# A change to a kernel

A Trainium2 kernel in Tile. Each change is traced through the code before it is run; then its result is given, and at the end why.

## The inputs

From the reference program:

~~~python
D_MODEL = 2048
BATCH = 1
SEQ = 512
DEPTH = 2
HEAD_DIM = 128
N_HEADS_NA = 6
N_HEADS_DIL = 6
N_HEADS_MEM = 4
W_NA = N_HEADS_NA * HEAD_DIM
W_DIL = N_HEADS_DIL * HEAD_DIM
W_MEM = N_HEADS_MEM * HEAD_DIM
MIX_WIDTH = W_NA + W_DIL + W_MEM
IN_SPLITS = (W_NA,) * 4 + (W_DIL,) * 4 + (W_MEM,) * 2
IN_COLS = sum(IN_SPLITS)
N_MEM = 256
GRID_W = 64
NA_WIN_ROWS = 8
NA_WIN_COLS = 16
NA_QCOL_BLOCK = 16
NA_KCOL_BLOCK = 32
DIL_CONFIGS = ((128, 1), (512, 4), (2048, 16))
ROPE_THETA = 10000.0
EPS = 1e-6
NEG = -1e30
SCALE = HEAD_DIM ** -0.5
kernel_name = "hybrid_natten_dilated_memory_encoder"
_drawn_inputs = setup_inputs
def setup_inputs(seed: int = 0) -> dict:
    key = jax.random.key(seed)
    ks = jax.random.split(key, 10)
    f32 = jnp.float32
    x = jax.random.normal(ks[0], (BATCH, SEQ, D_MODEL), f32)
    mem = jax.random.normal(ks[1], (BATCH, N_MEM, D_MODEL), f32)
    norm_g = 1.0 + 0.02 * jax.random.normal(ks[2], (DEPTH, D_MODEL), f32)
    w_in = jax.random.normal(ks[3], (DEPTH, D_MODEL, IN_COLS), f32) * D_MODEL ** -0.5
    na_rpb = 0.02 * jax.random.normal(ks[4], (DEPTH, N_HEADS_NA, 2 * NA_WIN_ROWS - 1, 2 * NA_WIN_COLS - 1), f32)
    mem_norm_g = 1.0 + 0.02 * jax.random.normal(ks[5], (D_MODEL,), f32)
    w_mem_kv = jax.random.normal(ks[6], (DEPTH, D_MODEL, 2 * W_MEM), f32) * D_MODEL ** -0.5
    w_out = jax.random.normal(ks[7], (DEPTH, MIX_WIDTH, D_MODEL), f32) * MIX_WIDTH ** -0.5
    final_g = 1.0 + 0.02 * jax.random.normal(ks[8], (D_MODEL,), f32)
    return {"x": x, "mem": mem, "norm_g": norm_g, "w_in": w_in, "na_rpb": na_rpb,
            "mem_norm_g": mem_norm_g, "w_mem_kv": w_mem_kv, "w_out": w_out, "final_g": final_g}
def setup_inputs(seed=0):
    import zlib
    import numpy as np
    out = dict(_drawn_inputs(seed))
    spreads = {}
    factors = {'norm_g': 8.0, 'na_rpb': 8.0, 'mem_norm_g': 8.0, 'final_g': 2.864}
    for name, (base, spread) in spreads.items():
        noise = np.random.default_rng([zlib.crc32(name.encode()), seed]).standard_normal(out[name].shape)
        drawn = base * np.exp(spread * noise) if base else spread * noise
        out[name] = __import__('jax').numpy.asarray(drawn.astype(out[name].dtype))
    for name, factor in factors.items():
        out[name] = (out[name] * factor).astype(out[name].dtype)
    return out
~~~

## The kernel

This version passes the check below.

~~~python
import math
from contextlib import ExitStack
import concourse.bass as bass
import concourse.tile as tile
from concourse import mybir
from concourse.masks import make_identity
from concourse._compat import with_exitstack
F32 = mybir.dt.float32
F32R = mybir.dt.float32r
I32 = mybir.dt.int32
BF16 = mybir.dt.bfloat16
AF = mybir.ActivationFunctionType
ALU = mybir.AluOpType
AX = mybir.AxisListType
PSUM = bass.MemoryType.PSUM
DRAM = bass.MemoryType.DRAM
P = 128
T = 512
D = 2048
KO = D // P
NL = 2
H_NA, H_DL, H_M = 6, 6, 4
NMEM = 256
SCALE = P ** -0.5
EPS = 1e-6
NEG = -1e30
W_HALF = 1024
AHEAD = 3
W_BUFS = 4
U_BUFS = 62
LAST = 2
NA_TIMES = (5.0, 1.3, 2.5)
DIL_TIMES = (7.0, 1.3, 3.0)
MEM_TIMES = (4.0, 0.7, 3.0)
FIRST_LOADS = (1, 3, 2, 2, 2, 2, 2, 2)
SEQ = (
    [("v", 0)]
    + [(s, h) for h in range(2) for s in ("naq", "nak")]
    + [("mk", h) for h in range(H_M)]
    + [("mv", 0)]
    + [("mq", h) for h in range(H_M)]
    + [(s, h) for h in range(2, 4) for s in ("naq", "nak")]
    + [("v", 1)]
    + [(s, h) for h in range(4, 6) for s in ("naq", "nak")]
    + [(s, h) for h in range(2) for s in ("dlq", "dlk")]
    + [("v", 2)]
    + [(s, h) for h in range(2, 6) for s in ("dlq", "dlk")]
    + [("g", j) for j in range(16)]
    + [("o", j) for j in range(16)]
)
MIX = [("m", h) for h in range(H_M)] + [("na", h) for h in range(H_NA)] + [("dl", h) for h in range(H_DL)]
NA_KB = [(0, 2), (0, 3), (1, 4), (2, 4)]
NA_OFF = [384, 0, 0, 640]
@with_exitstack
def hybrid_kernel(ctx: ExitStack, tc: tile.TileContext, xT, memT, gains, rpbw, wts, cs_tab, dil_tab, na_tab, outT):
    nc = tc.nc
    cpool = ctx.enter_context(tc.tile_pool(name="cpool", bufs=1))
    sb = ctx.enter_context(tc.tile_pool(name="sb", bufs=2))
    ps = ctx.enter_context(tc.tile_pool(name="ps", bufs=1, space=PSUM))
    dpool = ctx.enter_context(tc.tile_pool(name="dpool", bufs=1, space=DRAM))
    uid = [0]
    def nm(s):
        uid[0] += 1
        return f"{s}_{uid[0]}"
    def f32t(tag, bufs, n=T):
        return sb.tile([P, n], F32, tag=tag, bufs=bufs, name=nm(tag))
    def f32rt(tag, bufs, n=T):
        return sb.tile([P, n], F32R, tag=tag, bufs=bufs, name=nm(tag))
    def u32():
        return f32t("u", U_BUFS)
    def u32r():
        return f32rt("u", U_BUFS)
    def tmp(n=T):
        return sb.tile([P, T], F32, tag="tmp", bufs=4, name=nm("tmp"))[:, :n]
    def acc_bank():
        return ps.tile([P, T], F32, tag="acc", bufs=4, name=nm("acc"))
    def sc_bank():
        return ps.tile([P, T], F32, tag="sc", bufs=3, name=nm("sc"))
    def stat():
        return sb.tile([P, 1], F32, tag="stat", bufs=24, name=nm("stat"))
    ident = cpool.tile([P, P], F32, tag="ident", name="ident")
    make_identity(nc, ident)
    ones = cpool.tile([P, P], F32, tag="ones", name="ones")
    nc.gpsimd.memset(ones, 1.0)
    g_sb = cpool.tile([P, 4 * KO], F32, tag="g_sb", name="g_sb")
    nc.sync.dma_start(out=g_sb, in_=gains)
    dil_sb = cpool.tile([P, 7 * P], F32, tag="dil_sb", name="dil_sb")
    namask = cpool.tile([P, 7 * P], F32, tag="namask", name="namask")
    rope_c = cpool.tile([P, T], F32, tag="rope_c", name="rope_c")
    rope_s = cpool.tile([P, T], F32, tag="rope_s", name="rope_s")
    rstd = cpool.tile([P, T], F32, tag="rstd", name="rstd")
    rstd_tok = cpool.tile([P, 4], F32, tag="rstd_tok", name="rstd_tok")
    rstd_m = cpool.tile([P, NMEM], F32, tag="rstd_m", name="rstd_m")
    rstd_mtok = cpool.tile([P, 2], F32, tag="rstd_mtok", name="rstd_mtok")
    ssq = cpool.tile([P, T], F32, tag="ssq", name="ssq")
    xs = dpool.tile([KO, P, T], F32, tag="xs", name="xs")
    stream = []
    for layer in range(NL):
        at = 0
        for key in SEQ:
            tiles = 4 if key[0] in ("v", "mv") else 1
            if layer + 1 < NL or key not in [("o", j) for j in range(KO - LAST, KO)]:
                stream += [(layer, key, at + i // 2, i % 2) for i in range(2 * tiles)]
            at += tiles
    ready = []
    used = [0]
    first_loads = []
    def load_half(layer, at, half, pieces=1):
        raw, hi, lo = f32t("wr", W_BUFS, W_HALF), f32rt("wh", W_BUFS, W_HALF), f32rt("wl", W_BUFS, W_HALF)
        n = W_HALF // pieces
        for c in range(0, W_HALF, n):
            nc.sync.dma_start(out=raw[:, c:c + n], in_=wts[layer, at, :, half * W_HALF + c:half * W_HALF + c + n])
            split(raw[:, c:c + n], hi[:, c:c + n], lo[:, c:c + n])
        return hi, lo
    def next_half(layer, key):
        n = used[0]
        assert stream[n][:2] == (layer, key)
        while len(ready) < min(n + 1 + AHEAD, len(stream)):
            m = len(ready)
            if m < len(FIRST_LOADS):
                for _ in range(FIRST_LOADS[m]):
                    first_loads.pop(0)()
            ready.append(load_half(stream[m][0], stream[m][2], stream[m][3], 2 if m == 0 else 1))
        used[0] += 1
        w, ready[n] = ready[n], None
        return w
    def split(x, hi, lo):
        nc.scalar.copy(hi, x)
        nc.vector.tensor_tensor(lo, x, hi.bitcast(F32), ALU.subtract)
        return hi, lo
    def split_scaled(x, g, hi, lo):
        nc.scalar.activation(hi, x, AF.Copy, scale=g)
        nc.vector.scalar_tensor_tensor(lo, x, g, hi.bitcast(F32), ALU.mult, ALU.subtract)
        return hi, lo
    clock = [0.0]
    steps = []
    def pump():
        while steps and steps[0][0] <= clock[0]:
            steps.pop(0)[1]()
    def flush():
        while steps:
            steps.pop(0)[1]()
    def mm3(out, a, b, start, stop):
        nc.tensor.matmul(out, lhsT=a[0], rhs=b[0], start=start, stop=False)
        nc.tensor.matmul(out, lhsT=a[0], rhs=b[1], start=False, stop=False)
        nc.tensor.matmul(out, lhsT=a[1], rhs=b[0], start=False, stop=stop)
        clock[0] += 3 * out.shape[-1] / 2400.0
    def gemm_t(l, key, act, n=T):
        acc = acc_bank()
        for half in range(2):
            hi, lo = next_half(l, key)
            for k8 in range(8):
                ko = half * 8 + k8
                sl = slice(k8 * P, (k8 + 1) * P)
                mm3(acc[:, :n], (hi[:, sl], lo[:, sl]), act[ko], ko == 0, ko == KO - 1)
                pump()
        return acc
    def gemm_v(l, key, act, ntok, hook=None):
        accs = [acc_bank() for _ in range(ntok)]
        for q in range(8):
            hi, lo = next_half(l, key)
            if hook is not None:
                hook(q)
            for t in range(ntok):
                ts = slice(t * P, (t + 1) * P)
                for kk in range(2):
                    ko = 2 * q + kk
                    sl = slice(kk * 512, (kk + 1) * 512)
                    mm3(accs[t], (act[ko][0][:, ts], act[ko][1][:, ts]), (hi[:, sl], lo[:, sl]),
                        ko == 0, ko == KO - 1)
                    pump()
        return accs
    def add_square(src, first, n=T, acc=None):
        acc = ssq if acc is None else acc
        if first:
            nc.scalar.activation(acc[:, :n], src, AF.Square)
        else:
            sq = tmp(n)
            nc.scalar.activation(sq, src, AF.Square)
            nc.vector.tensor_tensor(acc[:, :n], acc[:, :n], sq, ALU.add)
    def rsqrt(out, src_ps, n):
        a = sb.tile([P, 4], F32, tag="rs", bufs=4, name=nm("rs"))[:, :n]
        nc.vector.tensor_scalar(a, src_ps, 1.0 / D, EPS, ALU.mult, ALU.add)
        u = sb.tile([P, 4], F32, tag="rs", bufs=4, name=nm("rs"))[:, :n]
        nc.vector.tensor_single_scalar(u.bitcast(I32), a.bitcast(I32), 1, op=ALU.logical_shift_right)
        nc.vector.tensor_scalar(out.bitcast(I32), u.bitcast(I32), -1.0, 1597463007.0, ALU.mult, ALU.add)
        for _ in range(3):
            nc.vector.tensor_tensor(u, out, out, ALU.mult)
            nc.vector.scalar_tensor_tensor(u, u, -0.5, a, ALU.mult, ALU.mult)
            nc.vector.scalar_tensor_tensor(out, u, 1.5, out, ALU.add, ALU.mult)
    def rms_scales(bc, tok, n, *accs):
        nt = n // P
        pt = sc_bank()
        for t in range(nt):
            for i, acc in enumerate(accs):
                nc.tensor.matmul(pt[:, t:t + 1], lhsT=acc[:, t * P:(t + 1) * P], rhs=ones[:, 0:1],
                                 start=i == 0, stop=i == len(accs) - 1)
        rsqrt(tok, pt[:, :nt], nt)
        pb = sc_bank()
        for t in range(nt):
            dg = sb.tile([P, P], F32, tag="dg", bufs=2, name=nm("dg"))
            nc.vector.tensor_scalar(dg, ident, tok[:, t:t + 1], None, ALU.mult)
            nc.tensor.matmul(pb[:, t * P:(t + 1) * P], lhsT=ones, rhs=dg, start=True, stop=True)
        if bc is not None:
            nc.scalar.copy(bc, pb[:, :n])
        return pb
    def attend(q, score, v, order, first, gap, wait):
        out = u32()
        probs, pts, bank = {}, {}, []
        def scores(qt):
            probs[qt] = score(qt)
        def transposes(n):
            tr = sc_bank()
            qs = order[n][1]
            w = len(qs) * P
            for i, (qt, col) in enumerate(qs):
                nc.tensor.transpose(tr[:, i * P:(i + 1) * P], probs[qt][:, col:col + P], ident)
            clock[0] += len(qs) * 0.107
            pts[n] = split(tr[:, :w], f32rt("pth", 2)[:, :w], f32rt("ptl", 2)[:, :w])
        def values(n):
            kt, qs = order[n]
            if n == 0:
                bank.append(ps.tile([P, T], F32, tag="pv", bufs=1, name=nm("pv")))
            c0 = qs[0][0] * P
            mm3(bank[0][:, c0:c0 + len(qs) * P], v[kt], pts.pop(n), n == 0, n == len(order) - 1)
            if n == len(order) - 1:
                nc.scalar.copy(out, bank[0])
        at = clock[0] + first
        for qt in range(4):
            steps.append((at, lambda qt=qt: scores(qt)))
            at += gap
        at += wait
        for n in range(len(order) + 1):
            if n < len(order):
                steps.append((at, lambda n=n: transposes(n)))
            if n > 0:
                steps.append((at, lambda n=n - 1: values(n)))
            at += 2 * gap
        steps.sort(key=lambda s: s[0])
        return out
    def softmax(s, w, neg_max, scale, src):
        l = stat()
        nc.scalar.activation(s[:, :w], src, AF.Exp, bias=neg_max, scale=scale, accum_out=l)
        r = stat()
        nc.vector.reciprocal(r, l)
        nc.vector.tensor_scalar(s[:, :w], s[:, :w], r, None, ALU.mult)
        return s
    def biased_scores(q, k, qt, k0, k1, bias):
        w = k1 - k0
        sc = sc_bank()
        qs = slice(qt * P, (qt + 1) * P)
        mm3(sc[:, :w], (q[0][:, qs], q[1][:, qs]), (k[0][:, k0:k1], k[1][:, k0:k1]), True, True)
        s = f32t("p", 4)
        neg_max = stat()
        nc.vector.tensor_tensor_reduce(out=s[:, :w], in0=sc[:, :w], in1=bias, scale=-1.0, scalar=3e38,
                                       op0=ALU.add, op1=ALU.min, accum_out=neg_max)
        return softmax(s, w, neg_max, -1.0, s[:, :w])
    def na_head(l, h, q, k, v):
        e = sb.tile([P, 384], F32, tag="e", bufs=2, name=nm("e"))
        nc.sync.dma_start(out=e, in_=rpbw[l, h])
        nab = sb.tile([P, 7 * P], F32, tag="nab", bufs=1, name=nm("nab"))
        ev = e.rearrange("p (r u c) -> p u r c", r=8, u=3)
        def score(cb):
            if cb == 0:
                for off, b0, nb in ((0, 0, 3), (384, 1, 2), (640, 0, 2)):
                    o = nab[:, off:off + nb * P].rearrange("p (u r c) -> p u r c", u=nb, r=8)
                    m = namask[:, off:off + nb * P].rearrange("p (u r c) -> p u r c", u=nb, r=8)
                    nc.gpsimd.tensor_tensor(o, ev[:, b0:b0 + nb], m, ALU.add)
            k0, k1 = NA_KB[cb]
            w = (k1 - k0) * P
            return biased_scores(q, k, cb, k0 * P, k1 * P, nab[:, NA_OFF[cb]:NA_OFF[cb] + w])
        order = []
        for kt in (0, 3, 1, 2):
            order.append((kt, [(cb, (kt - NA_KB[cb][0]) * P) for cb in range(4) if NA_KB[cb][0] <= kt < NA_KB[cb][1]]))
        return attend(q, score, v, order, *NA_TIMES)
    def dil_head(q, k, v):
        def score(qt):
            return biased_scores(q, k, qt, 0, T, dil_sb[:, (3 - qt) * P:(7 - qt) * P])
        return attend(q, score, v, [(kt, [(qt, kt * P) for qt in range(4)]) for kt in range(4)], *DIL_TIMES)
    def mem_head(q, mk, v):
        def score(qt):
            sc = sc_bank()
            qs = slice(qt * P, (qt + 1) * P)
            mm3(sc[:, :NMEM], (q[0][:, qs], q[1][:, qs]), mk, True, True)
            neg_max = stat()
            nc.vector.tensor_reduce(neg_max, sc[:, :NMEM], AX.X, ALU.max, negate=True)
            return softmax(f32t("p", 4), NMEM, neg_max, 1.0, sc[:, :NMEM])
        return attend(q, score, v, [(kt, [(qt, kt * P) for qt in range(4)]) for kt in range(2)], *MEM_TIMES)
    def act_tile(l, ko, x):
        return split_scaled(x, g_sb[:, l * KO + ko:l * KO + ko + 1], u32r(), u32r())
    xraw = []
    def load_x():
        x = f32t("p", 4)
        nc.sync.dma_start(out=x, in_=xT[len(xraw)])
        xraw.append(x)
    first_loads += [load_x] * KO
    act = []
    for l in range(NL):
        mem = []
        macc = sb.tile([P, NMEM], F32, tag="e", bufs=2, name=nm("macc")) if l == 0 else None
        def memory_tile():
            raw = u32()
            k2 = len(mem) // 2
            nc.sync.dma_start(out=raw.rearrange("p (k n) -> p k n", k=2),
                              in_=memT[2 * k2:2 * k2 + 2].rearrange("k p n -> p k n"))
            hi, lo = u32r(), u32r()
            for i in range(2):
                ko, c = 2 * k2 + i, slice(i * NMEM, (i + 1) * NMEM)
                mem.append(split_scaled(raw[:, c], g_sb[:, 2 * KO + ko:2 * KO + ko + 1], hi[:, c], lo[:, c]))
                if l == 0:
                    add_square(raw[:, c], ko == 0, NMEM, macc)
        def beside_first(q):
            if l == 0:
                for ko in range(len(act), min(2 * q + 4, KO)):
                    x = xraw[ko]
                    act.append(act_tile(0, ko, x))
                    add_square(x, ko == 0)
            if q == (6 if l == 0 else 1):
                rms_scales(rstd, rstd_tok, T, ssq)
        def qk_tile(key, scale):
            acc = gemm_t(l, key, act)
            t = u32()
            nc.vector.scalar_tensor_tensor(t, acc, scale, rstd, ALU.mult, ALU.mult)
            return split(t, u32r(), u32r())
        def rope_tile(key, scale):
            acc = gemm_t(l, key, act)
            t, u = u32(), tmp()
            nc.vector.scalar_tensor_tensor(t, acc, scale, rope_c, ALU.mult, ALU.mult)
            nc.vector.scalar_tensor_tensor(u[64:], acc[:64], scale, rope_s[:64], ALU.mult, ALU.mult)
            nc.vector.scalar_tensor_tensor(u[:64], acc[64:], scale, rope_s[64:], ALU.mult, ALU.mult)
            nc.vector.tensor_tensor(t, t, u, ALU.add)
            return split(t, u32r(), u32r())
        def v_split(accs, scales):
            out = []
            for t, acc in enumerate(accs):
                out.append(split_scaled(acc, scales[:, t:t + 1], u32r(), u32r()))
            return out
        def head_v(v, i):
            return [(hi[:, i * P:(i + 1) * P], lo[:, i * P:(i + 1) * P]) for hi, lo in v]
        def memory_heads():
            if l == 0:
                rms_scales(rstd_m, rstd_mtok, NMEM, macc)
            mk = []
            for h in range(H_M):
                if h % 2 == 0:
                    hi, lo = u32r(), u32r()
                t = tmp(NMEM)
                c = slice((h % 2) * NMEM, (h % 2 + 1) * NMEM)
                acc = gemm_t(l, ("mk", h), mem, NMEM)
                nc.vector.tensor_tensor(t, acc[:, :NMEM], rstd_m, ALU.mult)
                mk.append(split(t, hi[:, c], lo[:, c]))
            mv = v_split(gemm_v(l, ("mv", 0), mem, 2), rstd_mtok)
            for h in range(H_M):
                o["m", h] = mem_head(qk_tile(("mq", h), SCALE), mk[h], head_v(mv, h))
        o = {}
        for n in range(H_NA + H_DL):
            if n % 4 == 0:
                v = v_split(gemm_v(l, ("v", n // 4), act, 4, beside_first if n == 0 else None), rstd_tok)
                if n == 0:
                    if l == 0:
                        nc.sync.dma_start(out=namask, in_=na_tab)
                        nc.sync.dma_start(out=dil_sb, in_=dil_tab)
                    nc.sync.dma_start(out=rope_c, in_=cs_tab[0])
                    nc.sync.dma_start(out=rope_s, in_=cs_tab[1])
                    nc.gpsimd.tensor_tensor(rope_c, rope_c, rstd, ALU.mult)
                    nc.gpsimd.tensor_tensor(rope_s, rope_s, rstd, ALU.mult)
            if n == 2:
                memory_heads()
            if n < H_NA:
                q = qk_tile(("naq", n), SCALE)
                k = qk_tile(("nak", n), 1.0)
                for _ in range(4 if n < 2 else 0):
                    memory_tile()
                o["na", n] = na_head(l, n, q, k, head_v(v, n % 4))
            else:
                q = rope_tile(("dlq", n - H_NA), SCALE)
                k = rope_tile(("dlk", n - H_NA), 1.0)
                o["dl", n - H_NA] = dil_head(q, k, head_v(v, n % 4))
        mix = []
        for j, head in enumerate(MIX):
            acc = gemm_t(l, ("g", j), act)
            z, e = tmp(), tmp()
            nc.vector.tensor_tensor(z, acc, rstd, ALU.mult)
            nc.scalar.activation(e, z, AF.Exp, scale=-1.0)
            nc.vector.tensor_scalar(e, e, 1.0, None, ALU.add)
            nc.vector.reciprocal(e, e)
            y = o[head]
            nc.vector.tensor_tensor(y, y, z, ALU.mult)
            nc.vector.tensor_tensor(y, y, e, ALU.mult)
            mix.append(split(y, u32r(), u32r()))
        assert not steps
        act = []
        out = []
        for j in range(KO if l + 1 < NL else KO - LAST):
            old = f32t("p", 4)
            nc.sync.dma_start(out=old, in_=xT[j] if l == 0 else xs[j])
            acc = gemm_t(l, ("o", j), mix)
            x = u32()
            nc.vector.tensor_tensor(x, acc, old, ALU.add)
            add_square(x, j == 0)
            if l + 1 < NL:
                nc.sync.dma_start(out=xs[j], in_=x)
                act.append(act_tile(l + 1, j, x))
            else:
                nc.scalar.activation(x, x, AF.Copy, scale=g_sb[:, 3 * KO + j:3 * KO + j + 1])
                out.append(x)
    cols = range(KO - LAST, KO)
    olds, ws = [], []
    for j in cols:
        old = f32t("p", 4)
        nc.sync.dma_start(out=old, in_=xs[j])
        olds.append(old)
        ws.append([])
        for c in range(4):
            raw = u32()
            nc.sync.dma_start(out=raw, in_=wts[NL - 1, 80 - KO + j, :, c * T:(c + 1) * T])
            ws[-1].append(split(raw, u32r(), u32r()))
        out.append(u32())
    n = T // 2
    spans = [slice(0, n), slice(n, T)]
    squares = [[ssq[:, ts]] for ts in spans]
    def project(half, i):
        ts, j = spans[half], cols[i]
        acc = acc_bank()
        for ko in range(KO):
            w, sl = ws[i][ko // 4], slice(ko % 4 * P, (ko % 4 + 1) * P)
            mm3(acc[:, :n], (w[0][:, sl], w[1][:, sl]), (mix[ko][0][:, ts], mix[ko][1][:, ts]), ko == 0, ko == KO - 1)
        x = out[j][:, ts]
        nc.vector.tensor_tensor(x, acc[:, :n], olds[i][:, ts], ALU.add)
        sq = tmp(n)
        nc.scalar.activation(sq, x, AF.Square)
        squares[half].append(sq)
        nc.scalar.activation(x, x, AF.Copy, scale=g_sb[:, 3 * KO + j:3 * KO + j + 1])
    def scales(half):
        return rms_scales(None, rstd_tok[:, 2 * half:2 * half + 2], n, *squares[half])
    def finish(half, bc):
        ts = spans[half]
        for j, x in enumerate(out):
            nc.vector.tensor_tensor(x[:, ts], x[:, ts], bc[:, :n], ALU.mult)
            queue = nc.sync if j % 2 == 0 else nc.scalar
            queue.dma_start(out=outT[j][:, ts], in_=x[:, ts])
    project(0, 0)
    project(0, 1)
    project(1, 0)
    bc = scales(0)
    project(1, 1)
    finish(0, bc)
    finish(1, scales(1))
ROWS, GRID_W, CB = 8, 64, 16
def _tables(np):
    tok = np.arange(T).reshape(ROWS, 4, CB).transpose(1, 0, 2).reshape(T)
    half = P // 2
    inv = np.power(np.float32(10000.0), -np.arange(half, dtype=np.float32) / np.float32(half)).astype(np.float32)
    ang = tok.astype(np.float32)[None, :] * inv[:, None]
    cos, sin = np.cos(ang).astype(np.float32), np.sin(ang).astype(np.float32)
    cs = np.stack([np.concatenate([cos, cos]), np.concatenate([sin, -sin])])
    r, c = np.divmod(np.arange(P), CB)
    dlt = ((r[None, None] - r[:, None, None]) * GRID_W + (np.arange(7)[None, :, None] - 3) * CB
           + c[None, None] - c[:, None, None])
    n = (np.abs(dlt) <= 64).astype(int) + ((dlt % 4 == 0) & (np.abs(dlt) <= 256)) + (dlt % 16 == 0)
    dil = np.array([NEG, 0.0, math.log(2.0), math.log(3.0)], np.float32)[n].reshape(P, 7 * P)
    na = []
    for cb, blocks in ((1, (0, 1, 2)), (0, (0, 1)), (3, (2, 3))):
        col = cb * CB + c
        start = np.clip(col - CB // 2, 0, GRID_W - CB)
        for kb in blocks:
            kc = kb * CB + c
            ok = (kc[None] >= start[:, None]) & (kc[None] < start[:, None] + CB)
            na.append(np.where(ok, 0.0, NEG).astype(np.float32))
    return tok, cs, dil, np.concatenate(na, axis=1)
def _layout(np, i):
    tok, cs, dil, na = _tables(np)
    w_in, w_kv, w_out = (np.asarray(i[k], np.float32) for k in ("w_in", "w_mem_kv", "w_out"))
    start = {}
    at = 0
    for name, width in zip(("naq", "nak", "nav", "nag", "dlq", "dlk", "dlv", "dlg", "mq", "mg"),
                           (768,) * 8 + (512,) * 2):
        start[name] = at
        at += width
    wts = np.empty((NL, 80, P, D), np.float32)
    for l in range(NL):
        at = 0
        vcols = np.concatenate([w_in[l][:, start["nav"]:start["nav"] + 768],
                                w_in[l][:, start["dlv"]:start["dlv"] + 768]], axis=1)
        rows = np.concatenate([np.arange(P) + {"m": 12, "na": 0, "dl": 6}[s] * P + h * P for s, h in MIX])
        for s, j in SEQ:
            if s in ("v", "mv"):
                a = w_kv[l][:, 512:] if s == "mv" else vcols[:, j * 512:(j + 1) * 512]
                wts[l, at:at + 4] = a.reshape(4, 4, P, 512).transpose(0, 2, 1, 3).reshape(4, P, D)
                at += 4
                continue
            if s == "mk":
                a = w_kv[l][:, j * P:(j + 1) * P]
            elif s == "o":
                a = w_out[l][rows, j * P:(j + 1) * P]
            elif s == "g":
                head, h = MIX[j]
                c0 = start[head + "g"] + h * P if head != "m" else start["mg"] + h * P
                a = w_in[l][:, c0:c0 + P]
            else:
                a = w_in[l][:, start[s] + j * P:start[s] + (j + 1) * P]
            wts[l, at] = a.reshape(KO, P, P).transpose(1, 0, 2).reshape(P, D)
            at += 1
    gains = np.concatenate([np.asarray(g, np.float32).reshape(KO, P).T for g in
                            (i["norm_g"][0], i["norm_g"][1], i["mem_norm_g"], i["final_g"])], axis=1)
    pad = np.pad(np.asarray(i["na_rpb"], np.float32), ((0, 0), (0, 0), (0, 0), (16, 16)))
    rpbw = np.stack([pad[:, :, 7 - r:15 - r, 15 - c:63 - c] for r in range(ROWS) for c in range(CB)],
                    axis=2).reshape(NL, H_NA, P, ROWS * 48)
    return {
        "xT": np.ascontiguousarray(np.asarray(i["x"], np.float32)[0][tok].T).reshape(KO, P, T),
        "memT": np.ascontiguousarray(np.asarray(i["mem"], np.float32)[0].T).reshape(KO, P, NMEM),
        "gains": np.ascontiguousarray(gains),
        "rpbw": np.ascontiguousarray(rpbw),
        "wts": wts,
        "cs": np.ascontiguousarray(cs),
        "dil": np.ascontiguousarray(dil),
        "na": np.ascontiguousarray(na),
    }, tok
def kernel(**inputs):
    import numpy as np
    import concourse.bacc as bacc
    from concourse.bass_utils import run_bass_kernel_spmd
    arrays, tok = _layout(np, inputs)
    nc = bacc.Bacc("TRN2", target_bir_lowering=False, num_devices=1, dynamic_dma_scratch_size=1024)
    feeds, args = {}, []
    for name, a in arrays.items():
        feeds[f"in_{name}"] = a
        args.append(nc.dram_tensor(f"in_{name}", a.shape, F32, kind="ExternalInput").ap())
    args.append(nc.dram_tensor("outT", (KO, P, T), F32, kind="ExternalOutput").ap())
    with tile.TileContext(nc) as tc:
        hybrid_kernel(tc, *args)
    r = run_bass_kernel_spmd(nc, [feeds], core_ids=[0])
    got = np.asarray(r.results[0]["outT"]).reshape(D, T)
    out = np.empty((1, T, D), np.float32)
    out[0, tok] = got.T
    return out
~~~

## The check

Each version is built for the chip and then run in the instruction-level simulator with its race detector on. The run must end, and the outputs must be finite and agree with the reference within bounds. A version can fail by a data race, a semaphore race, a deadlock, NaN or inf, wrong values, a read of memory that it has not written, or a refusal by the build. The simulator fills memory that was never written with NaN and refuses most reads of bytes that still belong to an earlier tile. Tile gives a tile its slot at its first write; tiles of one tag take their slots in the order in which the code first writes them, while other ready work may be reordered; a deadlock over slots is found when the kernel is built. The race detector takes semaphore waits and drains, with what follows from them, as order. Queue order serves between TensorE's matmuls and transposes, except in the row-tile case below; on another engine it does not order a compute instruction's write after an earlier compute instruction's read, whatever the distance. It also counts as data races, when nothing orders them, two engines on one PSUM bank and 32-partition quadrant, reads included; two matmuls from different row tiles of one tiling mode into one bank and quadrant; and two Pool instructions in which different Q7 cores both read or both write the same 16 partitions, the cores being counted from each operand's start partition. A wait on an engine's compute instruction covers its earlier compute instructions. Most reads of SBUF or PSUM bytes last written under another tensor's name are refused, padding included.

## Change 1, to the kernel above

~~~diff
--- before.py
+++ after.py
@@ -35,11 +35,10 @@
 FIRST_LOADS = (1, 3, 2, 2, 2, 2, 2, 2)
 SEQ = (
     [("v", 0)]
-    + [(s, h) for h in range(2) for s in ("naq", "nak")]
+    + [(s, h) for h in range(4) for s in ("naq", "nak")]
+    + [("mv", 0)]
     + [("mk", h) for h in range(H_M)]
-    + [("mv", 0)]
     + [("mq", h) for h in range(H_M)]
-    + [(s, h) for h in range(2, 4) for s in ("naq", "nak")]
     + [("v", 1)]
     + [(s, h) for h in range(4, 6) for s in ("naq", "nak")]
     + [(s, h) for h in range(2) for s in ("dlq", "dlk")]
@@ -48,6 +47,9 @@
     + [("g", j) for j in range(16)]
     + [("o", j) for j in range(16)]
 )
+WPOS = {}
+for _key in SEQ:
+    WPOS[_key] = sum(4 if s in ("v", "mv") else 1 for s, _ in SEQ[:len(WPOS)])
 MIX = [("m", h) for h in range(H_M)] + [("na", h) for h in range(H_NA)] + [("dl", h) for h in range(H_DL)]
 NA_KB = [(0, 2), (0, 3), (1, 4), (2, 4)]
 NA_OFF = [384, 0, 0, 640]
@@ -182,8 +184,7 @@
         a = sb.tile([P, 4], F32, tag="rs", bufs=4, name=nm("rs"))[:, :n]
         nc.vector.tensor_scalar(a, src_ps, 1.0 / D, EPS, ALU.mult, ALU.add)
         u = sb.tile([P, 4], F32, tag="rs", bufs=4, name=nm("rs"))[:, :n]
-        nc.vector.tensor_single_scalar(u.bitcast(I32), a.bitcast(I32), 1, op=ALU.logical_shift_right)
-        nc.vector.tensor_scalar(out.bitcast(I32), u.bitcast(I32), -1.0, 1597463007.0, ALU.mult, ALU.add)
+        nc.vector.tensor_scalar(out.bitcast(I32), a.bitcast(I32), -0.5, 1597463007.0, ALU.mult, ALU.add)
         for _ in range(3):
             nc.vector.tensor_tensor(u, out, out, ALU.mult)
             nc.vector.scalar_tensor_tensor(u, u, -0.5, a, ALU.mult, ALU.mult)
@@ -205,8 +206,7 @@
             nc.scalar.copy(bc, pb[:, :n])
         return pb
     def attend(q, score, v, order, first, gap, wait):
-        out = u32()
-        probs, pts, bank = {}, {}, []
+        out, probs, pts, bank = [], {}, {}, []
         def scores(qt):
             probs[qt] = score(qt)
         def transposes(n):
@@ -220,11 +220,12 @@
         def values(n):
             kt, qs = order[n]
             if n == 0:
+                out.append(u32())
                 bank.append(ps.tile([P, T], F32, tag="pv", bufs=1, name=nm("pv")))
             c0 = qs[0][0] * P
             mm3(bank[0][:, c0:c0 + len(qs) * P], v[kt], pts.pop(n), n == 0, n == len(order) - 1)
             if n == len(order) - 1:
-                nc.scalar.copy(out, bank[0])
+                nc.scalar.copy(out[0], bank[0])
         at = clock[0] + first
         for qt in range(4):
             steps.append((at, lambda qt=qt: scores(qt)))
@@ -294,6 +295,7 @@
         nc.sync.dma_start(out=x, in_=xT[len(xraw)])
         xraw.append(x)
     first_loads += [load_x] * KO
+    cols_at = {KO - LAST - 5: KO - LAST, KO - LAST - 3: KO - LAST + 1}
     act = []
     for l in range(NL):
         mem = []
@@ -317,14 +319,19 @@
                     add_square(x, ko == 0)
             if q == (6 if l == 0 else 1):
                 rms_scales(rstd, rstd_tok, T, ssq)
+        def beside_mv(q):
+            for _ in range(2 if q in (2, 3) else 0):
+                memory_tile()
+            if q == 6 and l == 0:
+                rms_scales(rstd_m, rstd_mtok, NMEM, macc)
         def qk_tile(key, scale):
             acc = gemm_t(l, key, act)
-            t = u32()
+            t = tmp()
             nc.vector.scalar_tensor_tensor(t, acc, scale, rstd, ALU.mult, ALU.mult)
             return split(t, u32r(), u32r())
         def rope_tile(key, scale):
             acc = gemm_t(l, key, act)
-            t, u = u32(), tmp()
+            t, u = tmp(), tmp()
             nc.vector.scalar_tensor_tensor(t, acc, scale, rope_c, ALU.mult, ALU.mult)
             nc.vector.scalar_tensor_tensor(u[64:], acc[:64], scale, rope_s[:64], ALU.mult, ALU.mult)
             nc.vector.scalar_tensor_tensor(u[:64], acc[64:], scale, rope_s[64:], ALU.mult, ALU.mult)
@@ -338,8 +345,7 @@
         def head_v(v, i):
             return [(hi[:, i * P:(i + 1) * P], lo[:, i * P:(i + 1) * P]) for hi, lo in v]
         def memory_heads():
-            if l == 0:
-                rms_scales(rstd_m, rstd_mtok, NMEM, macc)
+            mv = v_split(gemm_v(l, ("mv", 0), mem, 2, beside_mv), rstd_mtok)
             mk = []
             for h in range(H_M):
                 if h % 2 == 0:
@@ -349,11 +355,12 @@
                 acc = gemm_t(l, ("mk", h), mem, NMEM)
                 nc.vector.tensor_tensor(t, acc[:, :NMEM], rstd_m, ALU.mult)
                 mk.append(split(t, hi[:, c], lo[:, c]))
-            mv = v_split(gemm_v(l, ("mv", 0), mem, 2), rstd_mtok)
             for h in range(H_M):
                 o["m", h] = mem_head(qk_tile(("mq", h), SCALE), mk[h], head_v(mv, h))
         o = {}
         for n in range(H_NA + H_DL):
+            if n == 4:
+                memory_heads()
             if n % 4 == 0:
                 v = v_split(gemm_v(l, ("v", n // 4), act, 4, beside_first if n == 0 else None), rstd_tok)
                 if n == 0:
@@ -364,13 +371,11 @@
                     nc.sync.dma_start(out=rope_s, in_=cs_tab[1])
                     nc.gpsimd.tensor_tensor(rope_c, rope_c, rstd, ALU.mult)
                     nc.gpsimd.tensor_tensor(rope_s, rope_s, rstd, ALU.mult)
-            if n == 2:
-                memory_heads()
+            for _ in range(4 if n == 3 else 0):
+                memory_tile()
             if n < H_NA:
                 q = qk_tile(("naq", n), SCALE)
                 k = qk_tile(("nak", n), 1.0)
-                for _ in range(4 if n < 2 else 0):
-                    memory_tile()
                 o["na", n] = na_head(l, n, q, k, head_v(v, n % 4))
             else:
                 q = rope_tile(("dlq", n - H_NA), SCALE)
@@ -384,14 +389,24 @@
             nc.scalar.activation(e, z, AF.Exp, scale=-1.0)
             nc.vector.tensor_scalar(e, e, 1.0, None, ALU.add)
             nc.vector.reciprocal(e, e)
-            y = o[head]
+            y, = o[head]
             nc.vector.tensor_tensor(y, y, z, ALU.mult)
             nc.vector.tensor_tensor(y, y, e, ALU.mult)
             mix.append(split(y, u32r(), u32r()))
         assert not steps
         act = []
         out = []
+        olds, ws = {}, {}
         for j in range(KO if l + 1 < NL else KO - LAST):
+            if l + 1 == NL and j in cols_at:
+                i = cols_at[j]
+                olds[i] = f32t("p", 4)
+                nc.sync.dma_start(out=olds[i], in_=xs[i])
+                ws[i] = []
+                for c in range(4):
+                    raw = u32()
+                    nc.sync.dma_start(out=raw, in_=wts[l, WPOS["o", i], :, c * T:(c + 1) * T])
+                    ws[i].append(split(raw, u32r(), u32r()))
             old = f32t("p", 4)
             nc.sync.dma_start(out=old, in_=xT[j] if l == 0 else xs[j])
             acc = gemm_t(l, ("o", j), mix)
@@ -405,28 +420,18 @@
                 nc.scalar.activation(x, x, AF.Copy, scale=g_sb[:, 3 * KO + j:3 * KO + j + 1])
                 out.append(x)
     cols = range(KO - LAST, KO)
-    olds, ws = [], []
-    for j in cols:
-        old = f32t("p", 4)
-        nc.sync.dma_start(out=old, in_=xs[j])
-        olds.append(old)
-        ws.append([])
-        for c in range(4):
-            raw = u32()
-            nc.sync.dma_start(out=raw, in_=wts[NL - 1, 80 - KO + j, :, c * T:(c + 1) * T])
-            ws[-1].append(split(raw, u32r(), u32r()))
-        out.append(u32())
+    out += [f32t("p", 4) for _ in cols]
     n = T // 2
     spans = [slice(0, n), slice(n, T)]
     squares = [[ssq[:, ts]] for ts in spans]
-    def project(half, i):
-        ts, j = spans[half], cols[i]
+    def project(half, j):
+        ts = spans[half]
         acc = acc_bank()
         for ko in range(KO):
-            w, sl = ws[i][ko // 4], slice(ko % 4 * P, (ko % 4 + 1) * P)
+            w, sl = ws[j][ko // 4], slice(ko % 4 * P, (ko % 4 + 1) * P)
             mm3(acc[:, :n], (w[0][:, sl], w[1][:, sl]), (mix[ko][0][:, ts], mix[ko][1][:, ts]), ko == 0, ko == KO - 1)
         x = out[j][:, ts]
-        nc.vector.tensor_tensor(x, acc[:, :n], olds[i][:, ts], ALU.add)
+        nc.vector.tensor_tensor(x, acc[:, :n], olds[j][:, ts], ALU.add)
         sq = tmp(n)
         nc.scalar.activation(sq, x, AF.Square)
         squares[half].append(sq)
@@ -435,15 +440,16 @@
         return rms_scales(None, rstd_tok[:, 2 * half:2 * half + 2], n, *squares[half])
     def finish(half, bc):
         ts = spans[half]
-        for j, x in enumerate(out):
-            nc.vector.tensor_tensor(x[:, ts], x[:, ts], bc[:, :n], ALU.mult)
-            queue = nc.sync if j % 2 == 0 else nc.scalar
-            queue.dma_start(out=outT[j][:, ts], in_=x[:, ts])
-    project(0, 0)
-    project(0, 1)
-    project(1, 0)
+        for j0 in range(0, KO, 4):
+            y = f32t("wr", W_BUFS, W_HALF).rearrange("p (j n) -> p j n", j=4)
+            for j in range(4):
+                nc.vector.tensor_tensor(y[:, j], out[j0 + j][:, ts], bc[:, :n], ALU.mult)
+            nc.sync.dma_start(out=outT[j0:j0 + 4, :, ts].rearrange("j p n -> p j n"), in_=y)
+    project(0, cols[0])
+    project(0, cols[1])
+    project(1, cols[0])
     bc = scales(0)
-    project(1, 1)
+    project(1, cols[1])
     finish(0, bc)
     finish(1, scales(1))
 ROWS, GRID_W, CB = 8, 64, 16
~~~

### Trace

**1. The diff, hunk by hunk.**
- `SEQ`: `naq/nak` 0–3 come first, then `mv`, `mk`, `mq`; the separate 2–3 entry goes.
- `WPOS`: maps each key to its weight tile index.
- `rsqrt`: the shift is merged into a multiply by -0.5; tag `rs`.
- `attend`: `out` becomes a list, filled in `values(0)`; tag `u`.
- `cols_at`: `{9: 14, 11: 15}`.
- `beside_mv`: memory tiles at q=2,3 and `rms_scales` at q=6.
- `qk_tile`, `rope_tile`: `t` moves from `u` to `tmp`.
- `memory_heads`: `mv` before `mk`, called at n=4; the first four memory tiles at n=3.
- Gate: `y, = o[head]`.
- Layer-1 output loop: `olds` and `ws` loaded at j=9 and j=11.
- Tail: `out` 14 and 15 in tag `p`, `project` indexed by column, `finish` stages four columns in a `wr` tile, one DMA each.

**2. Does the weight stream match use?** Use: n=0 takes v0, naq0, nak0; n=1..3 take naq/nak 1..3; n=4 calls `memory_heads()` before `n % 4 == 0`, so mv, mk0–3, mq0–3, then v1, naq4. `SEQ` has exactly that order, in both layers, so `assert stream[n][:2] == (layer, key)` holds. `_layout` packs by the same `SEQ`.
`WPOS`: the right side is evaluated before insertion, so `len(WPOS)` is the index. The total is 12+12+4+4+4+12+16+16 = 80, so `WPOS["o", 14]` = 78, equal to the removed `80 - KO + j`.

**3. Are `mem` entries written before use?** Four tiles at n=3 give `mem` 0..7. The hook runs before the matmuls of q. q=0..3 read entries 0..7; hooks 2 and 3 append 8..11 and 12..15; q=4 reads 8 and 9, q=7 reads 14 and 15. At q=6 all 16 squares are in `macc`, so `rms_scales(rstd_m, rstd_mtok, NMEM, macc)` reads a complete sum. `v_split(..., rstd_mtok)` and the `rstd_m` read in mk follow it. In layer 1 both persist in `cpool`.

**4. Can tag `e` (2 slots) lock up?** First writes run e0, e1, e2, macc, e3. `e2` needs e0 back, read in head 0's `score(0)` during naq1. `macc` needs e1 back, read during naq2. `e3` needs e2 back, read during naq3, before `na_head(3)` is traced. `macc` ends at mv's q=6, and e4 comes after. Every wait is on accesses traced earlier, so no cycle forms.

**5. Do 62 `u` slots hold around mv?** After head 3 is registered: act 32, v 8, outputs of heads 0–2 = 3, q and k 4, mem 8: total 55. Hook 2 adds 4 lasting slots with a peak of 60, leaving 59. Do hook 3's tiles overrun, with 59+2+1+2 = 64?
Clock from registration: mv issues 0.64 µs per `mm3`. Eight give 5.12, so score 0 (due at 5.0) goes out, clock 5.44. In q=2: 6.08; 6.72 lets out score 1, 7.20; 7.84 score 2, 8.32; 8.96 score 3 (due 8.9). All four scores precede hook 3, so q and k give back 4: 55, then at most 60, then 59.
Head 3's last `values` is due at 23.1; the clock by the end of mv is 20.48 plus 1.6 scores, 1.07 transposes and 1.12 of earlier values = 24.27, so it is emitted. v0 returns 8. Then act 32, outputs 4, mem 16, mv 4, mk 4 = 60. It fits.

**6. The gates by the same count.** Before gate j there are 32+2j+(16-j) slots, and its split needs 2 more: 63 at j=13. This concerns unchanged code, but must close: the splits of 13 and 14 may wait while the gemms of 14 and 15 go ahead, since `z`, `e` and `acc` do not need those slots. Those gemms free act. Order within the tag is kept.

**7. The tail's `u` and `p`.** Mix 32. At j=9: 9 outputs, then 8 `ws`. At j=11: 32+11+8 = 51; the loads peak at 51+6+1+2 = 60 and leave 59. x11, x12, x13 give 62, exactly the limit.
Tag `p` in write order: olds14, old9, old10, olds15, old11, old12, old13, out14, out15. The two `olds` stay; the other two slots rotate as each `old` is consumed by its add. At the end four are live, out of 4. `out` has 14 entries before `out += [...]`, so index 14 is right.

**8. The list form of `out`.** `o[...]` holds a list; `y, = o[head]` needs one entry. dl5 is read last, at gate 15; its last step is due 25.6 µs after registration, while each gate gemm takes over 10 µs. All earlier heads are long emitted. Exactly one append occurs per head. The copy into `out[0]` remains its first write.

**9. Bank `pv` (one).** Do two heads interleave there? na heads: the last values are due at 23.1 and the next head registers near 24.7, with its first values 15.3 later. mem heads: last at 12.6, next first at over 10.24+11.2. No overlap. PSUM stays at 4+3+1 banks; `rms_scales` inside mv takes `sc` banks with no step pumped in between.

**10. `rsqrt`.** Reading int32 bits, times -0.5, plus 1597463007, is computed in fp32, as the Trainium skill's VectorE page says of integer operands. Rounding is of the order of 128 in the bit pattern, about 1e-5 relative, the size the old form had. Three Newton steps remove it. `u` is written by `tensor_tensor(u, out, out, ...)` before it is read.

**11. Tag `tmp` (4).** `t` and `u` in `rope_tile` are both written in full: `t` by one instruction, `u` in two 64-partition halves. `t` ends with `split`, `u` with the add into `t`. The four final `sq` tiles fill the tag; nothing later takes it.

**12. `finish`.** `y` is `[P, 4, 256]` over 1024 elements; all four `y[:, j]` are written before the DMA. The sum reads one SBUF and one PSUM operand, allowed on VectorE by the PSUM page. The destination view is p, j, n, with partitions in dim 0 of the SBUF side, as the SBUF page requires. j0 = 0, 4, 8, 12 over two halves covers `outT`. Eight tiles rotate in 4 `wr` slots, each released by its DMA. `bc` holds one `sc` bank while `scales(1)` takes the other two.

**13. Weighing.** No fault was found. The riskiest new access is the memory tiles made inside mv, with `u` close to full; it is closed by score 3 being pumped before hook 3 and by the tail's sum of exactly 62. The forecast is that the version builds, runs to the end and agrees with the reference.

Verdict before the run: it passes the check (chance of passing: 88 in 100).

### Result

The version passed the check.

## Why change 1 passed

A near version deadlocked:

~~~text
DeadlockException: Deadlock detected!
Tile u_2848_14178 (needed by I-14179, InstTensorTensor from kernel.py::414) is waiting for a slot of tag 'u' of pool 'sb' (bufs=62); all of that tag's slots are held by u_2517_12093, u_2518_12094, u_2542_12217, u_2543_12218, u_2553_12290, u_2554_12291, u_2564_12363, u_2565_12364, u_2575_12436, u_2576_12437, u_2586_12509, u_2587_12510, u_2597_12582, u_2598_12583, u_2608_12655, u_2609_12656, u_2619_12728, u_2620_12729, u_2630_12801, u_2631_12802, u_2641_12874, u_2642_12875, u_2652_12947, u_2653_12948, u_2663_13020, u_2664_13021, u_2674_13093, u_2675_13094, u_2685_13166, u_2686_13167, u_2696_1323 [cut]
[cut]
~~~

From that version to this one:

~~~diff
--- before.py
+++ after.py
@@ -401,5 +401,5 @@
             if l + 1 == NL and j in cols_at:
                 i = cols_at[j]
-                olds[i] = u32()
+                olds[i] = f32t("p", 4)
                 nc.sync.dma_start(out=olds[i], in_=xs[i])
                 ws[i] = []
@@ -421,5 +421,5 @@
                 out.append(x)
     cols = range(KO - LAST, KO)
-    out += [u32() for _ in cols]
+    out += [f32t("p", 4) for _ in cols]
     n = T // 2
     spans = [slice(0, n), slice(n, T)]
~~~

The tightest place is tag `u`, with `U_BUFS = 62`, in layer 1's output loop. The 16 `mix` pairs (32 slots) and the 16 halves in `ws` must live until the last `project` that reads them, and all 14 `out` tiles until `finish`: 32+16+14 = 62, exactly full. The two `olds` and the last two `out` tiles fit because they use `f32t("p", 4)`, where each rotating `old` is released by its add.

The near version put those four tiles in `u`. After the loads at j=11 it held 32 (`mix`) + 11 (`x`) + 2 (`olds`) + 16 (`ws`) = 61. The next `x` makes 62, and the one for j=12 finds none. None of the 62 can be released before instructions that come later in the tag's order, so the wait is circular. The message agrees: an `InstTensorTensor` at `kernel.py::414`, the line `nc.vector.tensor_tensor(x, acc, old, ALU.add)`, waits for a `u` slot, and the printed holders come in pairs like the `mix` splits. The holder list is cut, so j=12 is likely, by count. Restoring only one of the two differing lines to `u` would also bring the count in code order above 62, to 64; whether it deadlocks was not run.

The deciding rule, that a tile waits for a free slot of its tag, is stated by the message; the counts come from the code.

On a chip. No chip run of this version is shown, and a pass in the simulator leaves that open.

The trace in hindsight. The forecast was right. Step 7 decided it: 51 slots before the second load, a peak of 60, then 59, and `x11, x12, x13 give 62, exactly the limit`; `p` ends with four live tiles out of four. Step 5's timing also recounts: score 3 goes out at 8.96 against 8.9, before the hook of q=3, so the four `q` and `k` slots return in time.

Two details are wrong, and neither touches the forecast. Step 12 says `The sum reads one SBUF and one PSUM operand`, but that instruction in `finish` is an `ALU.mult`; the operand rule it cites holds all the same. Step 6's formula `32+2j+(16-j)` leaves out the 8 slots of the last `v` and the `q` and `k` of the last dilated head, which are still held in the first gates (59 before gate 0, where the formula gives 48); it holds from gate 3 on, where the tight gates are.

Step 6 leaned on reordering of ready work past the waiting splits at the gates; the pass settles that no slot deadlock arises there. It also settles, in the simulator only, the merged `rsqrt` and the staged output DMAs.

To carry over. When weights or residuals are loaded early into a shared slot tag, add up every tile of that tag that must live until the kernel's last use, and compare the sum with `bufs` at each later first write; here four extra tiles, the two `olds` and the last two `out` tiles, were enough to deadlock.
